# A change to a kernel

A Trainium2 kernel in Tile. Each change is traced through the code before it is run; then its result is given, and at the end why.

## The inputs

From the reference program:

~~~python
D_MODEL = 1024
BATCH = 1
SEQ = 512
DEPTH = 2
MIX_HALF = D_MODEL // 2
GMLP_GROUPS = 4
GMLP_DIM = MIX_HALF // GMLP_GROUPS
GMLP_CHUNK = 128
HGRN_HEADS = 4
HGRN_DK = 128
HGRN_DV = MIX_HALF // HGRN_HEADS
HGRN_CHUNK = 32
A_WIDTH = GMLP_GROUPS * GMLP_DIM
B_KWIDTH = HGRN_HEADS * HGRN_DK
B_VWIDTH = HGRN_HEADS * HGRN_DV
MIX_SPLITS = (A_WIDTH, A_WIDTH, B_KWIDTH, B_KWIDTH, B_VWIDTH, B_VWIDTH)
MIX_IN = 2 * A_WIDTH + 2 * B_KWIDTH + 2 * B_VWIDTH
MIX_OUT = A_WIDTH + B_VWIDTH
RWKV_HEAD = 64
RWKV_HEADS = D_MODEL // RWKV_HEAD
RWKV_DECAY_LORA = 64
RWKV_AAA_LORA = 64
RWKV_GATE_LORA = 128
D_FF = ((8 * D_MODEL // 3 + 127) // 128) * 128
N_EXPERTS = 8
TOP_K = 2
D_FF_EXPERT = D_FF // 2
N_EVEN = (DEPTH + 1) // 2
N_ODD = DEPTH // 2
RMS_EPS = 1e-6
LN_EPS = 1e-5
GN_EPS = 64e-5
F32 = jnp.float32
kernel_name = 'hybrid_gmlp_hgrn2_rwkv7_moe'
_first_inputs = setup_inputs
_narrow_inputs = setup_inputs
~~~

The reference program's inputs, by name, type and shape:

~~~text
x: float32 [1, 512, 1024]
norm_mix_g: float32 [2, 1024]
norm_ffn_g: float32 [2, 1024]
norm_out_g: float32 [1024]
mix_w_in: float32 [1, 1024, 3072]
mix_w_out: float32 [1, 1024, 1024]
gmlp_norm_g: float32 [1, 4, 128]
gmlp_w_s: float32 [1, 4, 128, 128]
gmlp_b_s: float32 [1, 4, 128]
hgrn_lb_logits: float32 [2, 512]
hgrn_onorm_g: float32 [1, 128]
ffn_w_gate: float32 [1, 1024, 2816]
ffn_w_up: float32 [1, 1024, 2816]
ffn_w_down: float32 [1, 2816, 1024]
rwkv_mix: float32 [1, 6, 1024]
rwkv_w_r: float32 [1, 1024, 1024]
rwkv_w_k: float32 [1, 1024, 1024]
rwkv_w_v: float32 [1, 1024, 1024]
rwkv_w_o: float32 [1, 1024, 1024]
rwkv_w0: float32 [1, 1024]
rwkv_w1: float32 [1, 1024, 64]
rwkv_w2: float32 [1, 64, 1024]
rwkv_a0: float32 [1, 1024]
rwkv_a1: float32 [1, 1024, 64]
rwkv_a2: float32 [1, 64, 1024]
rwkv_g1: float32 [1, 1024, 128]
rwkv_g2: float32 [1, 128, 1024]
rwkv_k_k: float32 [1, 1024]
rwkv_k_a: float32 [1, 1024]
rwkv_r_k: float32 [1, 16, 64]
rwkv_ln_g: float32 [1, 1024]
rwkv_ln_b: float32 [1, 1024]
moe_router: float32 [1, 1024, 8]
moe_router_b: float32 [1, 8]
moe_w_gate: float32 [1, 8, 1024, 1408]
moe_w_up: float32 [1, 8, 1024, 1408]
moe_w_down: float32 [1, 8, 1408, 1024]
~~~

## The kernel

This version passes the check below. Parts that the changes do not touch are left out, as marked.

~~~python
from contextlib import ExitStack
import numpy as np
import concourse.bass as bass
import concourse.tile as tile
from concourse import mybir
F32 = mybir.dt.float32
F32R = mybir.dt.float32r
F16 = mybir.dt.float16
BF16 = mybir.dt.bfloat16
U32 = mybir.dt.uint32
I32 = mybir.dt.int32
AF = mybir.ActivationFunctionType
OP = mybir.AluOpType
# ... lines 14 to 16 left out
KD = D // 128
NTT = T // 128
C = 64
NCH = T // C
# ... lines 21 to 77 left out
for _n, _w in (("g_mix0", 8), ("g_ffn0", 8), ("g_mix1", 8), ("g_ffn1", 8), ("g_out", 8),
               ("lb0", 4), ("lb1", 4), ("onorm", 1), ("gnorm", 4),
               ("mix", 48), ("w0", 8), ("a0", 8), ("k_k", 8), ("k_a", 8), ("r_k", 8)):
    VEC[_n] = slice(_o, _o + _w)
    _o += _w
class Trunk:
    def __init__(self, ctx, tc, I):
        self.ctx, self.tc, self.nc, self.I = ctx, tc, tc.nc, I
# ... lines 86 to 90 left out
        self.small = ctx.enter_context(tc.tile_pool(name="small", bufs=2))
# ... lines 92 to 104 left out
        self.ident = c.tile([128, 128], F32, name="ident")
        nc.gpsimd.affine_select(self.ident, self.ones, pattern=[[-1, 128]], base=0, channel_multiplier=1,
# ... lines 107 to 109 left out
        nc.vector.tensor_scalar(self.omm, mixv, -1.0, 1.0, op0=OP.mult, op1=OP.add)
        self.omka = c.tile([128, KD], F32, name="omka")
        nc.vector.tensor_scalar(self.omka, self.vec[:, VEC["k_a"]], -1.0, 1.0, op0=OP.mult, op1=OP.add)
        self.msk = c.tile([128, 2, C], F32, name="msk")
        nc.gpsimd.memset(self.msk, 1.0)
        self.ind2 = c.tile([128, 2], F32, name="ind2")
        nc.gpsimd.memset(self.ind2, 0.0)
        for q in range(2):
            nc.gpsimd.memset(self.ind2[q * 64:q * 64 + 64, q:q + 1], 1.0)
# ... lines 119 to 123 left out
        nc.vector.tensor_mul(self.indr, self.ind2[:, None, :].to_broadcast([128, KD, 2]),
                             self.vec[:, VEC["r_k"], None].to_broadcast([128, KD, 2]))
# ... lines 126 to 131 left out
        nc.tensor.transpose(pgm[:1, :128], gm[:, 0:1], self.ident)
# ... lines 133 to 141 left out
        nc.vector.tensor_scalar(sx, ip2, 512.0, None, op0=OP.mult)
        c1 = c.tile([128, 1], F32, name="c1")
        nc.vector.tensor_scalar(c1, p2, 2.0 ** -20, None, op0=OP.mult)
        isx = c.tile([128, 1], F32, name="isx")
        nc.vector.tensor_scalar(isx, p2, 2.0 ** -9, None, op0=OP.mult)
        c2 = c.tile([128, 1], F32, name="c2")
        nc.vector.tensor_scalar(c2, ip2, 2.0 ** -17, None, op0=OP.mult)
        cs = c.tile([128, 1], F32, name="cs")
        nc.vector.tensor_mul(cs, p2, p2)
        nc.vector.tensor_scalar(cs, cs, 2.0 ** -14, None, op0=OP.mult)
# ... lines 152 to 161 left out
    def ps(self):
        return self.psp.tile([128, 512], F32, name="ps")
# ... lines 164 to 180 left out
    def split(self, pool, src, name, bufs):
        nc = self.nc
        hi, lo = (pool.tile([128, T], F32R, name=name, bufs=2 * bufs) for _ in range(2))
# ... lines 184 to 186 left out
    def mm_w(self, ps, w, x, k0, ktot, order=None):
# ... lines 188 to 196 left out
    def mm_x(self, pss, src, x):
        nc = self.nc
        nb, nk = src.shape[0], src.shape[2]
        for b in range(nb):
            hi, lo = self.weight(src[b])
            for j in range(nk):
                k = b * nk + j
                xh, xl = x[k]
                for i, ps in enumerate(pss):
                    s = slice(i * 128, (i + 1) * 128)
# ... lines 207 to 217 left out
        ps = self.ps()
# ... lines 219 to 229 left out
    def bcast_rows(self, r, out=None):
        nc = self.nc
        rh = self.small.tile([128, NTT], F32R, name="rh")
        nc.vector.tensor_copy(rh, r)
        rl = self.small.tile([128, NTT], F32, name="rl")
        nc.vector.tensor_sub(rl, r, rh.bitcast(F32))
        ps = self.ps()
        for m, z in enumerate((rh.bitcast(F32), rl)):
            d = self.tmp.tile([128, T], F32R, name="tmp", bufs=5)
            for i in range(NTT):
                nc.vector.tensor_scalar(d[:, i * 128:(i + 1) * 128], self.ident, z[:, i:i + 1], None, op0=OP.mult)
# ... lines 241 to 245 left out
    def scaled(self, gname, k, pair):
# ... lines 247 to 249 left out
        self.nc.vector.scalar_tensor_tensor(lo, self.h[k], g, hi.bitcast(F32), op0=OP.mult, op1=OP.subtract)
        return hi, lo
    def next_pair(self):
        return [self.xgp.tile([128, T + 1], F32R, name="xg", bufs=2 * KD) for _ in range(2)]
    def even_mixer(self):
        nc, tc, I = self.nc, self.tc, self.I
        with ExitStack() as ctx:
# ... lines 257 to 259 left out
            for k in range(KD):
                xg.append(self.scaled("g_mix0", k, [p.tile([128, T], F32R, name="xg", bufs=2 * KD) for _ in range(2)]))
# ... lines 262 to 284 left out
            nc.vector.tensor_scalar(oml, lb, -1.0, 1.0, op0=OP.mult, op1=OP.add)
# ... lines 286 to 302 left out
            for hh in range(4):
# ... lines 304 to 306 left out
                nc.vector.tensor_scalar(f, f, oml[:, hh:hh + 1], lb[:, hh:hh + 1], op0=OP.mult, op1=OP.add)
                kk = p.tile([128, NCH, C], F32, name="kk", bufs=4)
                nc.vector.tensor_scalar(kk, f.rearrange("p (c s) -> p c s", c=NCH), -1.0, 1.0, op0=OP.mult, op1=OP.add)
                nc.scalar.activation(f, f, AF.Ln)
                b = self.t()
                nc.vector.tensor_tensor_scan(b, scanm.rearrange("p c s -> p (c s)"), f, 0.0, OP.mult, OP.add)
# ... lines 313 to 315 left out
                nc.vector.tensor_sub(bc3, b3, b3[:, :, C // 2 - 1:C // 2].to_broadcast([128, NCH, C]))
# ... lines 317 to 325 left out
                nc.vector.tensor_mul(k2, kk[:, :NCH - 1], ro[:, :NCH - 1, None].to_broadcast([128, NCH - 1, C]))
# ... lines 327 to 330 left out
            for hh in range(4):
                pq = self.ps()
                self.mm_w(pq, self.weight(I["w_q"][hh]), xg, 0, KD)
                q = self.t()
                nc.vector.tensor_mul(q, pq, rB)
                nc.scalar.activation(q, q, AF.Silu)
                nc.vector.tensor_mul(qd[hh], qd[hh], q.rearrange("p (c s) -> p c s", c=NCH))
            pi = [self.ps() for _ in range(NTT)]
# ... lines 339 to 345 left out
            for hp in range(2):
# ... lines 347 to 354 left out
                nc.vector.copy_predicated(ss, keep[:, None, None, :].to_broadcast([128, 2, NTT, C]).bitcast(U32), pss)
                sm += [ss[:, 0], ss[:, 1]]
            kst = []
            for hh in range(4):
                pt = self.ps().rearrange("p (i s) -> p i s", i=NTT)
                for i in range(NTT):
                    n = 2 if i < NTT - 1 else 1
                    nc.tensor.transpose(pt[:n * 64, i], ks[hh][:, 2 * i:2 * i + n].rearrange("p c s -> p (c s)"), self.ident)
                kt = p.tile([128, NTT, 128], F32, name="kst", bufs=4)
                nc.scalar.activation(kt[:, :NTT - 1], pt[:, :NTT - 1], AF.Copy)
                nc.scalar.activation(kt[:64, NTT - 1], pt[:64, NTT - 1], AF.Copy)
                kst.append(kt)
            po = [self.ps() for _ in range(NTT)]
            R = [None] * 4
# ... lines 369 to 376 left out
            for c in range(NCH):
# ... lines 378 to 382 left out
                for hh in range(4):
                    hs = slice(hh * 128, (hh + 1) * 128)
# ... lines 385 to 389 left out
                    if c < NCH - 1:
                        nc.tensor.matmul(pinc[:, hs], kst[hh][q0:q0 + 64, i], vc, start=True, stop=True)
                        rn = p.tile([128, 128], F32, name="R", bufs=8)
                        if c:
                            nc.vector.scalar_tensor_tensor(rn, R[hh], rho[hh][:, c:c + 1], pinc[:, hs],
                                                           op0=OP.mult, op1=OP.add)
                        else:
                            nc.vector.tensor_copy(rn, pinc[:, hs])
                        R[hh] = rn
# ... lines 399 to 409 left out
            nc.vector.tensor_scalar(ms, oss.rearrange("p i h -> p (i h)"), 1.0 / 128, None, op0=OP.mult)
            ro = self.rsqrt(ms, self.eps6, "orms")
            for i in range(NTT):
                for hh in range(4):
                    hs = slice(hh * 128, (hh + 1) * 128)
                    nc.vector.tensor_scalar(oz[i][:, hs], oz[i][:, hs], ro[:, i * 4 + hh:i * 4 + hh + 1], None, op0=OP.mult)
            pv = [self.ps() for _ in range(NTT)]
# ... lines 417 to 428 left out
            for i in range(NTT):
                for g in range(4):
                    gs = slice(g * 128, (g + 1) * 128)
                    nc.vector.tensor_scalar(vn[i][:, gs], vn[i][:, gs], mv[:, i * 4 + g, 0:1], rv[:, i * 4 + g:i * 4 + g + 1],
                                            op0=OP.subtract, op1=OP.mult)
            y = {}
            for hh in range(4):
# ... lines 436 to 440 left out
                pt = self.ps()
                for i in range(NTT):
                    nc.tensor.transpose(pt[:, i * 128:(i + 1) * 128], oz[i][:, hh * 128:(hh + 1) * 128], self.ident)
                m = self.t()
                nc.vector.scalar_tensor_tensor(m, pt, self.v("onorm"), z, op0=OP.mult, op1=OP.mult)
                y[4 + hh] = (self.split(p, m, "xg", KD))
            for g in range(4):
# ... lines 448 to 452 left out
                nc.vector.scalar_tensor_tensor(m.rearrange("p (i s) -> p i s", i=NTT),
                                               pm.rearrange("p (i s) -> p i s", i=NTT), self.v("gnorm", g),
                                               bs[:, g:g + 1, :].to_broadcast([128, NTT, 128]), op0=OP.mult, op1=OP.add)
# ... lines 456 to 474 left out
        nc, tc, I = self.nc, self.tc, self.I
# ... lines 476 to 504 left out
    def rwkv(self, hpool):
        nc, tc, I = self.nc, self.tc, self.I
# ... lines 507 to 514 left out
        s_xs, s_xn, s_kb, s_ca, s_xk = (ExitStack() for _ in range(5))
# ... lines 516 to 522 left out
        def lerp_w(src, groups, prev):
            raw = self.wp.tile([128, KD, 128], F32, name="wraw", bufs=3)
            nc.sync.dma_start(raw, src)
            for i, c0, c1 in groups:
                m = (mixv if prev else omm)[:, i * 8:i * 8 + 8]
                nc.gpsimd.tensor_mul(raw[:, :, c0:c1], raw[:, :, c0:c1], m[:, :, None].to_broadcast([128, KD, c1 - c0]))
# ... lines 529 to 532 left out
        def keep_rows(i):
            for b in range(2):
                pt = self.ps()
                for j in range(4):
                    nc.tensor.transpose(pt[:, j * 128:(j + 1) * 128], self.h[4 * b + j][:, i * 128:(i + 1) * 128], self.ident)
                t = xkp.tile([128, T + 1], F32R, name="xk", bufs=16).bitcast(F32)[:, :T]
                if b:
                    nc.scalar.activation(t, pt, AF.Copy)
                else:
                    nc.vector.tensor_copy(t, pt)
# ... lines 543 to 562 left out
            nc.vector.tensor_add(ts[0], ts[0], ts[1])
            return ts[0]
        rB = self.hp.tile([128, T + 1], F32, name="rB", bufs=1)
        nc.gpsimd.memset(rB[:, 0:1], 0.0)
        h1 = hidden_mm(first, 0)
        r = self.rms_stats(self.parts)
        h1 += hidden_mm(first, 1)
        self.bcast_rows(r, out=rB[:, 1:])
        t = hidden(h1)
        nc.scalar.activation(t[:64], t[:64], AF.Tanh)
        wa = xs()
        nc.scalar.activation(wa[0], t, AF.Copy)
        nc.vector.tensor_sub(wa[1], t, wa[0].bitcast(F32))
        second = [lerp_w(I["g1"], GG, prev) for prev in (0, 1)]
        h2 = hidden_mm(second, 0) + hidden_mm(second, 1)
        self.xgc.close()
        cap = pool(s_ca, "ca", Rt)
        scanm = cap.tile([128, NCH, C], F32, name="scanm")
        nc.gpsimd.memset(scanm, 1.0)
        nc.gpsimd.memset(scanm[:, :, 0:1], 0.0)
        xkp = pool(s_xk, "xk", Rt)
        xn = []
        for k in range(KD):
            t = xnp.tile([128, T + 1], F32, name="xn", bufs=KD)
# ... lines 587 to 603 stand in the diff
                nc.scalar.activation(t, xn[k][:, :T], AF.Copy, scale=self.v("mix", i * 8 + k))
            else:
                nc.vector.tensor_scalar(t, xn[k][:, :T], self.v("mix", i * 8 + k), None, op0=OP.mult)
            x = self.t()
            nc.vector.scalar_tensor_tensor(x, xn[k][:, 1:], omm[:, i * 8 + k:i * 8 + k + 1], t,
                                           op0=OP.mult, op1=OP.add)
            hi, lo = pair
            nc.scalar.activation(hi, x, AF.Copy)
            eng.tensor_sub(lo, x, hi.bitcast(F32))
            return hi, lo
        def stream(i, k):
            return mixed(i, k, xs())
        cum = [cap.tile([128, T], F32, name="cum", bufs=KD) for _ in range(KD)]
        al = {n: cap.tile([128, T], F32, name="al", bufs=KD) for n in range(KD)}
        ahead = stream(0, 0)
        hi2, lo2 = self.weight(I["wa2"])
        for n in range(KD):
            for q, dst, b in ((0, cum, "w0"), (1, al, "a0")):
                s = slice(64 * q, 64 * q + 64)
                p_ = self.ps()
                nc.tensor.matmul(p_, hi2[s, n], wa[0][s], start=True, stop=False)
                nc.tensor.matmul(p_, hi2[s, n], wa[1][s], start=False, stop=False)
                nc.tensor.matmul(p_, lo2[s, n], wa[0][s], start=False, stop=True)
                last = nc.scalar.activation(dst[n], p_, AF.Sigmoid, bias=self.v(b, n))
            nc.vector.tensor_tensor_scan(cum[n], scanm.rearrange("p c s -> p (c s)"), cum[n], 0.0, OP.mult, OP.add)
# ... lines 629 to 643 left out
        PE = rp.tile([128, KD, NCH], F32, name="pe")
        KBt = kbp.tile([128, KD, NTT, 4, C], F32, name="KB")
        KB = [KBt[:, n] for n in range(KD)]
        xk = []
        P = [z.rearrange("p (i e s) -> p i e s", i=NTT, e=2) for z in cum]
        RK = [rp.tile([128, NTT, 4, C], F32, name="RK", bufs=KD) for _ in range(KD)]
        pr = [self.ps() for _ in range(KD)]
        for k in range(KD):
            xh, xl = stream(0, k) if k else ahead
            hi, lo = (z[:, 0] for z in self.weight(I["w_rk"][k:k + 1].rearrange("k p c -> p k c")))
            for n in range(KD):
                s = slice(n * 128, (n + 1) * 128)
# ... lines 656 to 658 left out
            for j in ([], [], [], [0, 1], [2, 3], [4, 5], [6], [7])[k]:
                xk.append(mixed(2, j, [xkp.tile([128, T + 1], F32R, name="xk", bufs=16)[:, :T] for _ in range(2)]))
        for n in range(KD):
            ip = KB[n][:, :, 1:3].rearrange("p i e s -> p i (e s)")
            ex = after(nc.scalar.activation(ip, cum[n].rearrange("p (i s) -> p i s", i=NTT), AF.Exp, scale=DEC), last)
            ex = after(nc.scalar.activation(cum[n], cum[n], AF.Exp, scale=-DEC), last)
            nc.gpsimd.tensor_copy(PE[:, n], cum[n].rearrange("p (c s) -> p c s", c=NCH)[:, :, C - 1])
        for n in range(KD):
            nc.vector.tensor_mul(RK[n][:, :, 0:4:3], pr[n].rearrange("p (i e s) -> p i e s", i=NTT, e=2), P[n])
        bon = self.bon
        prods, rns = {}, {}
        def key1(n):
            kb, kk = KB[n], RK[n][:, :, 1:3].rearrange("p i e s -> p i (e s)")
            pk = self.ps()
            pk3 = pk.rearrange("p (i s) -> p i s", i=NTT)
            sq, t = self.t(), self.t()
            nc.scalar.activation(t, al[n], AF.Identity, scale=self.v("k_a", n), bias=omka[:, n:n + 1])
            mmk[n] = self.mm_w(pk, self.weight(I["w_k"][n]), xk, 0, KD)
            nc.scalar.activation(kk, pk3, AF.Copy, scale=self.v("k_k", n))
            nc.scalar.activation(sq.rearrange("p (i s) -> p i s", i=NTT), kk, AF.Square)
            hi, lo = xs()
            nc.scalar.activation(hi, sq, AF.Copy)
            nc.gpsimd.tensor_sub(lo, sq, hi.bitcast(F32))
            nc.vector.tensor_mul(t, t, pk)
# ... lines 683 to 701 stand in the diff
            for e in range(2):
                nc.gpsimd.tensor_mul(z[:, :, e], RK[n][:, :, 3 * e], KB[n][:, :, 3 * e])
            zs[n] = z.rearrange("p i e s -> p (i e s)")
        def bonus(n, pre):
            z = zs.pop(n)
            pq = self.ps()[:, :8].rearrange("p (i h) -> p i h", i=NTT)
            for i in range(NTT):
                after(nc.tensor.matmul(pq[:, i], z[:, i * 128:(i + 1) * 128], self.indr[:, n], start=True, stop=True), pre)
            nc.scalar.activation(bon[:, :, 2 * n:2 * n + 2], pq, AF.Copy)
        def key3(n):
            rn, kb, a = rns.pop(n), KB[n], al[n].rearrange("p (i s) -> p i s", i=NTT)
# ... lines 713 to 720 stand in the diff
            nc.vector.tensor_mul(RK[n][:, :, 1:3, 1:], RK[n][:, :, 1:3, 1:], P[n][:, :, :, :C - 1])
        def flip(c, hf):
            n4 = slice(hf * 4, hf * 4 + 4)
            s_ = self.t().rearrange("p (n t) -> p n t", n=4)
            blk = KBt[:, n4].rearrange("p n i e s -> p n (i e s)")[:, :, c * 128:(c + 1) * 128]
            if hf == 0 and c % 2:
                for j in range(4):
                    nc.scalar.activation(s_[:, j], blk[:, j], AF.Copy, scale=PE[:, 4 * hf + j, c:c + 1])
            else:
                nc.gpsimd.tensor_mul(s_, blk, PE[:, n4, c:c + 1].to_broadcast([128, 4, 128]))
            return s_
        def flop(c, hf, s_, kt=None, pre=None):
            pt = self.ps()
            for j in range(4):
                tr = nc.tensor.transpose(pt[:, j * 128:(j + 1) * 128], s_[:, j], self.ident)
                if pre is not None:
                    after(tr, pre)
            kt = kt or self.t()
            nc.scalar.activation(kt, pt, AF.Copy)
            nc.sync.dma_start(kbt_d[c, hf], kt)
        def v_mm(b, kp, pv, w, xs_):
            hi, lo = w
            for j in range(2):
                k = 2 * kp + j
                xh, xl = xs_[j]
                for i in range(NTT):
                    s = slice(i * 128, (i + 1) * 128)
                    for x, w_, st, sp in ((xh, hi, k == 0, False), (xh, lo, False, False), (xl, hi, False, k == KD - 1)):
                        last = nc.tensor.matmul(pv[i], x[:, s], w_[:, j], start=st, stop=sp)
# ... lines 750 to 759 left out
        def v_prep(k):
            if k < 2:
                pair = [cap.tile([128, T], F32R, name="al", bufs=KD) for _ in range(2)]
            elif k < 4:
                pair = [cap.tile([128, T], F32R, name="cum", bufs=KD) for _ in range(2)]
            else:
                pair = [xkp.tile([128, T + 1], F32R, name="xk", bufs=16)[:, :T] for _ in range(2)]
# ... lines 767 to 778 left out
        pv = [self.ps() for _ in range(NTT)]
# ... lines 780 to 815 left out
        BS = [[None] * NCH for _ in range(NH)]
        AK = [[None] * NTT for _ in range(NH)]
        NT, XA = [None] * 2, [None] * 2
        flat = "p i e s -> p (i e s)"
        AKt = {}
        for th in range(2):
            for hf in range(NH):
                for i in (2 * th, 2 * th + 1):
                    AKt[hf, i] = scp.tile([128, 4, 2, C], F32, name="ak", bufs=8)
        for th in range(2):
            XA[th] = [scp.tile([128, 2, 16, 32], F32, name="X", bufs=2), None]
        for th in range(2):
            XA[th][1] = scp.tile([128, 2, 16, 32], F32, name="A21", bufs=2)
        def scores(th):
            X, A21 = XA[th]
            for hf in range(NH):
                for c in range(4 * th, 4 * th + 4):
# ... lines 833 to 837 left out
                    nat = slice(64 * e, 64 * e + 64)
                    q0 = 64 * (1 - e)
                    lo, hi = slice(q0, q0 + 32), slice(q0 + 32, q0 + 64)
                    ps = [self.ps().rearrange("p (h t) -> p h t", h=4) for _ in range(2)]
                    for j in range(4):
                        for b in range(2):
                            q = slice(64 * b, 64 * b + 64)
                            blk = lambda z: z[hf * 4 + j].rearrange(flat)[q, c * 128:(c + 1) * 128]
                            nc.tensor.matmul(ps[b][:, j], blk(KB), blk(RK), start=True, stop=True)
                    hs = slice(hf * 8, hf * 8 + 8)
                    for b in range(2):
                        h_ = slice(hf * 8 + b, hf * 8 + 8, 2)
                        mb = msk[:, 0:1, :].to_broadcast([128, 4, C])
                        ma = msk[nat, 1:2, :].to_broadcast([64, 4, C])
# ... lines 852 to 854 left out
                        if th:
# ... lines 856 to 861 left out
                    if th:
# ... lines 863 to 871 left out
        def invert(th):
            X = XA[th][0].rearrange("p i h t -> p (i h) t")
            sq = lambda: xsp.tile([128, 32, 32], F32, name="xs", bufs=2)
            A = sq()
            nc.vector.transpose(A, X.rearrange("p n t -> p t n"))
            N = sq()
            nc.gpsimd.memset(N, 0.0)
            nc.gpsimd.memset(N.rearrange("p a b -> p (a b)")[:, 0:1024:33], -1.0)
            for j in range(31):
                m, w = 31 - j, j + 1
                t = A[:, :w, :m].rearrange("p b a -> p a b")
                nc.vector.tensor_mul(t, A[:, j + 1:, j:j + 1].to_broadcast([128, m, w]),
                                     N[:, j:j + 1, :w].to_broadcast([128, m, w]))
                nc.vector.tensor_sub(N[:, j + 1:, :w], N[:, j + 1:, :w], t)
                yield
            NTc = sq()
            nc.vector.transpose(NTc.rearrange("p n t -> p t n"), N)
            NNc = scp.tile([128, 32, 32], F32, name="X", bufs=2)
            inv_end[0] = nc.vector.transpose(NNc.rearrange("p n s -> p s n"), N.rearrange("p t s -> p s t"))
            NN[th] = NTc, NNc
            yield
        def run(g, n=99):
            for _ in range(n):
                if next(g, "end") == "end":
# ... lines 896 to 902 stand in the diff
                nc.scalar.activation(nt[b, :, 32:], NTc[b], AF.Copy)
                nc.vector.tensor_copy(nt[a, :, :32], NTc[a])
            NT[th] = nt
            A21 = XA[th][1].rearrange("p i h t -> p (i h) t")
            G = [self.t().rearrange("p (n s) -> p n s", n=16) for _ in range(2)]
            S_ = [(b, e) for b in range(2) for e in range(2)]
            part = {e: (slice(64 - 64 * e, 96 - 64 * e), slice(96 - 64 * e, 128 - 64 * e)) for e in range(2)}
            pg = {k: self.ps().rearrange("p (n s) -> p n s", n=16) for k in S_}
            for b, e in S_:
                lo, hi = part[e]
                for n in range(16):
                    nc.tensor.matmul(pg[b, e][hi, n], A21[lo, 16 * b + n], NNc[lo, 16 * b + n], start=True, stop=True)
                nc.scalar.activation(G[b][hi], pg[b, e][hi], AF.Copy)
            pm = {k: self.ps().rearrange("p (n s) -> p n s", n=16) for k in S_}
            for b, e in S_:
                lo, hi = part[e]
                for n in range(16):
                    nc.tensor.matmul(pm[b, e][lo, n], G[b][hi, n], nt[hi, 16 * b + n, 32:], start=True, stop=True)
                nc.scalar.activation(nt[lo, 16 * b:16 * b + 16, 32:], pm[b, e][lo], AF.Copy)
        pend = [(0, flip(0, 1))]
        for c, _ in enumerate(scores(0)):
            if c < NCH - 2:
                pend.append((c + 1, flip(c + 1, 1)))
            if pend:
                f, s_ = pend.pop(0)
                flop(f, 1, s_)
        inv = invert(0)
        pv = [self.ps() for _ in range(NTT)]
        pair = lambda: (lambda z: [z[:, 0], z[:, 1]])(xvp.tile([128, 2, T], F32R, name="xv", bufs=2))
        xv = [mixed(3, 0, pair()), mixed(3, 1, pair())]
        w = self.weight(I["w_vk"][1, 0])
        run(inv, 2)
        def v_next(kp):
            v_mm(1, kp, pv, vw.pop(), xv[2 * kp:2 * kp + 2])
            if kp < 3:
                for k in (2 * kp + 2, 2 * kp + 3):
                    xv.append(mixed(3, k, pair()))
                vw.append(self.weight(I["w_vk"][1, kp + 1]))
        vw = [w]
        for m, _ in enumerate(scores(1)):
            if m in (2, 5):
                v_next(m // 3)
            run(inv, 3)
        v_next(2)
        run(inv)
        inv = invert(1)
        run(inv, 4)
        v_next(3)
        v_out(1, pv, [self.t() for _ in range(NTT)])
        s_inv.close()
# ... lines 953 to 967 stand in the diff
            e, i = c % 2, c // 2
            nat, opp = slice(64 * e, 64 * e + 64), slice(64 * (1 - e), 64 * (1 - e) + 64)
            vu = sp.tile([128, 512], F32, name="vu", bufs=3)
            nc.sync.dma_start(vu[nat], v_d[c * 64:(c + 1) * 64, hf * 512:(hf + 1) * 512])
            kt = None
            if c < NCH - 1:
                kt = sp.tile([128, 512], F32, name="kt", bufs=3)
# ... lines 975 to 984 stand in the diff
                                 skip_group_check=True)
            z = self.t()
            nc.scalar.activation(z[opp], pyz[opp], AF.Copy)
            st[hf] = e, i, nat, opp, vu, kt, pyz, z
        def step2(hf, c):
            e, i, nat, opp, vu, kt, pyz, z = st[hf]
            pu = self.ps()
            for hd in range(8):
                hs = slice(hd * 64, hd * 64 + 64)
                nc.tensor.matmul(pu[opp, hs], NT[i // 2][opp, (i % 2) * 16 + hf * 8 + hd], z[opp, hs], start=True, stop=True)
            nc.scalar.activation(vu[opp], pu[opp], AF.Copy)
        def step3(hf, c):
            e, i, nat, opp, vu, kt, pyz, z = st[hf]
            if c == NCH - 1:
                return
            n4 = slice(hf * 4, hf * 4 + 4)
            pst = self.ps()[:, :256].rearrange("p (n v) -> p n v", n=4)
            for hd in range(8):
                j, q = divmod(hd, 2)
# ... lines 1004 to 1021 stand in the diff
                hs = slice(hd * 64, hd * 64 + 64)
                nc.tensor.matmul(pyz[nat, hs], BS[hf][c][:, hd], vu[:, hs], start=(c == 0 and hd == 0), stop=True,
                                 skip_group_check=True)
            if e == 0:
                if i < 2:
                    Y[i, hf] = sp.tile([128, 512], F32, name="Y", bufs=4)
                elif hf == 0:
                    z = xsp.tile([128, 2, 512], F32, name="xs", bufs=2)
                    Y[i, 0], Y[i, 1] = z[:, 0], z[:, 1]
            nc.scalar.activation(Y[i, hf][nat], pyz[nat], AF.Copy)
        def norm(i, hf):
            yf = Y[i, hf]
            y = yf.rearrange("p (h d) -> p h d", h=8)
            cs = slice(hf * 512, (hf + 1) * 512)
            v = self.t()
            nc.sync.dma_start(v, v_d[i * 128:(i + 1) * 128, cs])
            v3 = v.rearrange("p (h d) -> p h d", h=8)
            nc.gpsimd.tensor_mul(v3, v3, bon[:, i, hf * 8:hf * 8 + 8, None].to_broadcast([128, 8, 64]))
# ... lines 1040 to 1047 stand in the diff
            nc.vector.tensor_reduce(var, sq.rearrange("p (h d) -> p h d", h=8), axis=mybir.AxisListType.X, op=OP.add)
            nc.scalar.activation(var, var, AF.Sqrt, scale=1.0 / 64, bias=eps_gn[:, 0:1])
            nc.vector.reciprocal(var, var)
            nc.vector.tensor_mul(y, y, var[:, :, None].to_broadcast([128, 8, 64]))
            nc.gpsimd.tensor_mul(yf, yf, lng[:, cs])
            nc.vector.tensor_add(yf, yf, v)
            pg = self.ps()
            ts = slice(i * 128, (i + 1) * 128)
            w = [z[:, cs] for z in g2]
            nc.tensor.matmul(pg, gh[0][:, ts], w[0], start=True, stop=False)
            nc.tensor.matmul(pg, gh[0][:, ts], w[1], start=False, stop=False)
            nc.tensor.matmul(pg, gh[1][:, ts], w[0], start=False, stop=True)
            nc.vector.tensor_mul(yf, yf, pg)
        def steps(c):
            for f in (step1, step2, step3, step4):
                for hf in range(NH):
                    f(hf, c)
        def steps(c, g=None):
            for f in (step1, step2, step3, step4):
                for hf in range(NH):
                    f(hf, c)
                    if g:
                        run(g, 1)
        for c in range(4):
# ... lines 1072 to 1074 left out
        lng, lnb = (scp.tile([128, D], F32, name="X", bufs=2) for _ in range(2))
# ... lines 1076 to 1078 left out
        g2 = [scp.tile([128, D], F32R, name="A21", bufs=2) for _ in range(2)]
# ... lines 1080 to 1082 left out
        def half(a):
            out = []
            for m in range(KD // 2):
                pt = self.ps()
                for n in (2 * m, 2 * m + 1):
                    for i in range(2):
                        o = (n % 2) * 256 + i * 128
                        nc.tensor.transpose(pt[:, o:o + 128], Y[2 * a + i, n // 4][:, (n % 4) * 128:(n % 4 + 1) * 128],
                                            self.ident)
                hi, lo = (scp.tile([128, 2, 256], F32R, name="bs", bufs=16) for _ in range(2))
                src = pt.rearrange("p (n t) -> p n t", n=2)
                nc.scalar.activation(hi, src, AF.Copy)
                nc.vector.tensor_sub(lo, src, hi.bitcast(F32))
                out += [(hi[:, n], lo[:, n]) for n in range(2)]
            return out
        held, raws, yy = {}, {}, {}
        order = [(b, kp) for b in range(2) for kp in range(KD // 2)]
        def out_mm(hf, pss, done):
            for m, (b, kp) in enumerate(order[::-1] if hf else order):
                if not (hf and m < 2):
                    if not (hf and m < 3):
                        raws[b, kp] = self.raw_w(I["w_oo"][b, kp])
                    held[b, kp] = self.split_w(raws[b, kp], 2)
                hi, lo = held[b, kp]
                for j in range(2):
                    yh, yl = yy[hf][2 * kp + j]
                    first, last = m % 4 == 0 and j == 0, m % 4 == 3 and j == 1
                    for a in range(2):
                        s = slice(a * 128, a * 128 + 128)
                        for z, w, f, l in ((yh, hi, first, False), (yh, lo, False, False), (yl, hi, False, last)):
                            nc.tensor.matmul(pss[a][b], z[:, s], w[:, j], start=f, stop=l)
                if m % 4 == 3:
                    done(b)
# ... lines 1116 to 1122 stand in the diff
                for a in range(2):
                    nc.scalar.activation(P[:, a, b], A[a][b], AF.Copy)
                    if b == 0:
                        A[a][1] = self.ps()
            yy[0] = half(0)
            return out_mm(0, A, done)
        steps(4)
        norm(0, 0)
        norm(0, 1)
        steps(5)
        norm(1, 0)
        norm(1, 1)
        fill = None
        for f in (step1, step2, step3, step4):
            for hf in range(NH):
                f(hf, 6)
            if f is step3:
                fill = out0()
            elif fill:
                run(fill, 1)
        norm(2, 0)
        norm(2, 1)
        for f in (step1, step2, step4):
# ... lines 1146 to 1172 left out
    def moe(self, out, rw, stop=False):
        nc, tc, I = self.nc, self.tc, self.I
        ys_d = [tc.dram_tile([SLOTS, D // 2], F32, name=f"ys_d{b}") for b in range(2)]
        X = mybir.AxisListType.X
        L, Rt = "left", "right"
        st = ExitStack()
        def pool(name, side, **kw):
            return st.enter_context(tc.tile_pool(name=name, bufs=1, side=side, reuse_waits="tile", **kw))
# ... lines 1181 to 1184 left out
        banks = lambda n: [self.ps() for _ in range(n)]
# ... lines 1186 to 1190 left out
        ht = [kp.tile([128, D], F32, name="ht", bufs=NTT) for _ in range(NTT)]
# ... lines 1192 to 1195 left out
        nc.vector.tensor_mul(gr, gr, self.vec[:, VEC["g_ffn1"]][:, :, None].to_broadcast([128, KD, NE]))
# ... lines 1197 to 1224 left out
        def logits(hf, a, b, src, last):
# ... lines 1226 to 1237 left out
            X = self.ps()
            for j in range(4):
                nc.tensor.transpose(X[:, j * 128:(j + 1) * 128], hs[:, j * 128:(j + 1) * 128], self.ident)
# ... lines 1241 to 1245 left out
            for j in range(4):
                nc.tensor.matmul(Z[:, a * NE:(a + 1) * NE], t[:, j * 128:(j + 1) * 128], gr[:, 4 * b + j],
                                 start=(first and j == 0), stop=(last and j == 3), skip_group_check=True)
        def route(hf):
            h2 = slice(2 * hf, 2 * hf + 2)
# ... lines 1251 to 1255 left out
            nc.vector.tensor_scalar(rs[:, h2], rk[:, h2], sx[:, 0:1], None, op0=OP.mult)
            def rows16(a):
                i = 2 * hf + a
                t = p.tile([128, D], F32, name="r4", bufs=2)
                ins = nc.vector.scalar_tensor_tensor(t, ht[i], rs[:, i:i + 1], gB, op0=OP.mult, op1=OP.mult)
# ... lines 1261 to 1266 left out
            for a in range(2):
                i = 2 * hf + a
                nc.vector.scalar_tensor_tensor(Lg[:, i], Z[:, a * NE:(a + 1) * NE], rk[:, i:i + 1], rb, op0=OP.mult, op1=OP.add)
# ... lines 1270 to 1272 left out
            for k in range(2):
                nc.vector.tensor_tensor(oh[:, h2, k], i2[:, h2, k:k + 1].to_broadcast([128, 2, NE]),
                                        io8[:, None, :].to_broadcast([128, 2, NE]), op=OP.is_equal)
            chosen = nc.vector.tensor_add(sel[:, h2], oh[:, h2, 0], oh[:, h2, 1])
            pin(rows16(1), chosen)
            for a in range(2):
                i = 2 * hf + a
                q = Z[:, 64 + a * NE:64 + (a + 1) * NE]
                for b in range(i):
                    nc.tensor.matmul(q, oneb, sel[:, b], start=(b == 0), stop=False, skip_group_check=True)
                nc.tensor.matmul(q, tri, sel[:, i], start=(i == 0), stop=True, skip_group_check=True)
            if hf:
                for i in range(NTT):
                    nc.tensor.matmul(Z[:, 128:128 + NE], oneb, sel[:, i], start=(i == 0), stop=(i == NTT - 1),
                                     skip_group_check=True)
            pp = Z[:, 64:64 + 2 * NE].rearrange("p (a e) -> p a e", a=2)
            nc.vector.tensor_scalar(posm[:, h2], sel[:, h2], -1024.0, 1024.0, op0=OP.mult, op1=OP.add)
# ... lines 1290 to 1292 left out
            nc.vector.tensor_reduce(pos[:, h2], po2[:, h2], axis=X, op=OP.add)
# ... lines 1294 to 1332 left out
        tiles, at = [], 0
# ... lines 1334 to 1347 left out
        def gather(e):
# ... lines 1349 to 1353 left out
            for g in range(6):
                m = min(3, 2 * KD - 3 * g)
                ps = self.ps()
                for j in range(m):
                    a, k = divmod(3 * g + j, KD)
# ... lines 1359 to 1380 left out
        nc.vector.tensor_scalar(wgt[:, :, 0], wgt[:, :, 1], 1.0, None, op0=OP.add)
        nc.vector.reciprocal(wgt[:, :, 0], wgt[:, :, 0])
        nc.vector.tensor_mul(wgt[:, :, 1], wgt[:, :, 1], wgt[:, :, 0])
        two = small("two", 2, NTT, 2)
        nc.vector.tensor_scalar(two[:, 0], pos, float(CAP - 1), None, op0=OP.min)
        nc.vector.scalar_tensor_tensor(two[:, 0], i2, float(CAP), two[:, 0], op0=OP.mult, op1=OP.add)
        nc.vector.tensor_scalar(two[:, 1], ovf, -1.0, 1.0, op0=OP.mult, op1=OP.add)
        nc.vector.tensor_mul(two[:, 1], two[:, 1], wgt)
        nc.vector.tensor_scalar(two[:, 1], two[:, 1], cs[:, 0:1], None, op0=OP.mult)
# ... lines 1390 to 1393 left out
        nc.vector.tensor_mul(dif, dif, swp[:, None, :].to_broadcast([128, 2, NTT]))
# ... lines 1395 to 1405 left out
        nc.scalar.activation(id16, self.ident, AF.Copy)
# ... lines 1407 to 1409 left out
        def prepare(j):
# ... lines 1411 to 1417 left out
            low = nc.vector.scalar_tensor_tensor(w[:, 1], raw, 2048.0, w[:, 0], op0=OP.mult, op1=OP.subtract)
# ... lines 1419 to 1433 left out
        def emit_rows(e, b):
            done = []
            for j, (s, n) in enumerate(tiles):
                if e * CAP < s + n <= (e + 1) * CAP:
                    pt = self.ps()
                    for z in range(4):
                        nc.tensor.transpose(pt[:n, z * 128:(z + 1) * 128], YT[j][:, 4 * b + z, :n], self.ident)
                    if e == NE - 1 and b:
                        yh, yl = (spare(F32R) for _ in range(2))
                        nc.scalar.activation(yh[:n], pt[:n], AF.Copy)
                        nc.vector.tensor_sub(yl[:n], pt[:n], yh[:n].bitcast(F32))
# ... lines 1445 to 1447 left out
                    nc.scalar.activation(yr[:n], pt[:n], AF.Copy)
# ... lines 1449 to 1462 left out
        def last(i, b, t):
# ... lines 1464 to 1467 left out
            else:
                nc.vector.tensor_scalar(fss[:, i, :1], fss[:, i, :1], 1.0 / D, 1e-6, op0=OP.mult, op1=OP.add)
# ... lines 1470 to 1476 left out
        def combine(t, i, b, w, pre=None):
            hs = ht[i][:, b * 512:(b + 1) * 512]
            op = nc.vector.scalar_tensor_tensor(hs, t, w, hs, op0=OP.mult, op1=OP.add)
# ... lines 1480 to 1485 left out
        def rows(u_op):
# ... lines 1487 to 1489 left out
            for _ in range(2):
# ... lines 1491 to 1493 left out
        for e in range(NE):
            xe = xes.pop(e)
            hh = q.tile([128, 2, FF, CAP], F16, name="hh", bufs=2)
            for f in range(FF):
# ... lines 1498 to 1506 left out
                u_op = nc.vector.scalar_tensor_tensor(u, ps[1], c2[:, 0:1], g, op0=OP.mult, op1=OP.mult)
# ... lines 1508 to 1515 left out
            for j in range(KD * FF):
                n, f = divmod(j, FF)
# ... lines 1518 to 1533 left out
    def finish(self, ht, fss, oB, out, i, zo=None):
# ... lines 1535 to 1538 left out
        for b in (1, 0):
            hs = slice(b * 512, (b + 1) * 512)
# ... lines 1541 to 1543 left out
            else:
                nc.vector.scalar_tensor_tensor(o, ht[:, hs], r[:, 0:1], oB[:, hs], op0=OP.mult, op1=OP.mult)
            nc.sync.dma_start(out[i * 128:(i + 1) * 128, hs], o)
    def overflow(self, ht, oh, wgt, ovf, cnti, x16, isx, oB, out):
        nc, tc, I = self.nc, self.tc, self.I
        top = nc.values_load(cnti[0:1, NE:NE + 1], min_val=0, max_val=T)
        with tc.If(top > CAP):
            with tc.tile_pool(name="over", bufs=1, side="left") as p:
# ... lines 1552 to 1555 left out
                nc.vector.tensor_mul(go, oh[:, :, 0], g2[:, :, 0:1].to_broadcast([128, NTT, NE]))
                nc.vector.tensor_mul(tm, oh[:, :, 1], g2[:, :, 1:2].to_broadcast([128, NTT, NE]))
                nc.vector.tensor_add(go, go, tm)
                xg = [p.tile([128, T], F32, name="xg", bufs=KD) for _ in range(KD)]
                for i in range(NTT):
                    t = p.tile([128, D], F32, name="r4", bufs=2)
                    nc.vector.tensor_add(t, x16[i][:, 0], x16[i][:, 1])
                    for k in range(KD):
                        pt = self.ps()[:, :128]
                        nc.tensor.transpose(pt, t[:, k * 128:(k + 1) * 128], self.ident)
                        nc.vector.tensor_scalar(xg[k][:, i * 128:(i + 1) * 128], pt, isx[:, 0:1], None, op0=OP.mult)
# ... lines 1567 to 1571 left out
                for i in range(NTT):
# ... lines 1573 to 1575 left out
                    nc.vector.tensor_scalar(fss[:, i, :1], fss[:, i, :1], 1.0 / D, 1e-6, op0=OP.mult, op1=OP.add)
                    self.finish(ht[i], fss[:, i], oB, out, i)
    def over_expert(self, e, p, xg, go, ht):
        nc, I = self.nc, self.I
# ... lines 1580 to 1592 left out
        po = [[self.ps() for _ in range(2)] for _ in range(NTT)]
        for f in range(FF):
            w = p.tile([128, D], F32, name="od", bufs=2)
            for n in range(KD):
                b, j = divmod(n * FF + f, 8)
# ... lines 1598 to 1602 left out
        for i in range(NTT):
            for b in range(2):
                s = slice(b * 512, (b + 1) * 512)
                nc.vector.scalar_tensor_tensor(ht[i][:, s], po[i][b], go[:, i, e:e + 1], ht[i][:, s],
                                               op0=OP.mult, op1=OP.add)
def trunk(tc, I, out, stages=("mix", "ffn", "rwkv", "moe")):
# ... lines 1609 to 1648 left out
~~~

## The check

Each version is built for the chip and then run in the instruction-level simulator with its race detector on. The run must end, and the outputs must be finite and agree with the reference within bounds. A version can fail by a data race, a semaphore race, a deadlock, NaN or inf, wrong values, a read of memory that it has not written, or a refusal by the build. The simulator fills memory that was never written with NaN and refuses most reads of bytes that still belong to an earlier tile. Tile gives a tile its slot at its first write; tiles of one tag take their slots in the order in which the code first writes them, while other ready work may be reordered; a deadlock over slots is found when the kernel is built. The race detector takes semaphore waits and drains, with what follows from them, as order. Queue order serves between TensorE's matmuls and transposes, except in the row-tile case below; on another engine it does not order a compute instruction's write after an earlier compute instruction's read, whatever the distance. It also counts as data races, when nothing orders them, two engines on one PSUM bank and 32-partition quadrant, reads included; two matmuls from different row tiles of one tiling mode into one bank and quadrant; and two Pool instructions in which different Q7 cores both read or both write the same 16 partitions, the cores being counted from each operand's start partition. A wait on an engine's compute instruction covers its earlier compute instructions. Most reads of SBUF or PSUM bytes last written under another tensor's name are refused, padding included.

## Change 1, to the kernel above

~~~diff
--- before.py
+++ after.py
@@ -587,17 +587,18 @@
             nc.gpsimd.memset(t[:, 0:1], 0.0)
             nc.vector.scalar_tensor_tensor(t[:, 1:], self.h[k], self.v("g_mix1", k), rB[:, 1:], op0=OP.mult, op1=OP.mult)
             xn.append(t)
-        ind8 = cap.tile([128, NTT, 8], F32R, name="ind8")
-        sel8 = cap.tile([8, NTT, 128], F32R, name="sel8")
+        ind8 = cap.tile([128, NTT, 40], F32R, name="ind8")
+        sel8 = cap.tile([40, NTT, 128], F32R, name="sel8")
         wide = self.t()
         nc.gpsimd.memset(wide, 0.0)
         for i in range(NTT):
-            nc.gpsimd.tensor_copy(wide[:, 10 * i:10 * i + 2], self.ind2)
-        nc.gpsimd.tensor_copy(ind8.rearrange("p i h -> p (i h)"), wide[:, :32])
+            for o in (0, 32):
+                nc.gpsimd.tensor_copy(wide[:, 42 * i + o:42 * i + o + 2], self.ind2)
+        nc.gpsimd.tensor_copy(ind8.rearrange("p i h -> p (i h)"), wide[:, :160])
         pt = self.ps()
         for i in range(NTT):
-            nc.tensor.transpose(pt[:8, i * 128:(i + 1) * 128], wide[:, 8 * i:8 * i + 8], self.ident)
-        nc.scalar.activation(sel8.rearrange("p i c -> p (i c)"), pt[:8], AF.Copy)
+            nc.tensor.transpose(pt[:40, i * 128:(i + 1) * 128], wide[:, 40 * i:40 * i + 40], self.ident)
+        nc.scalar.activation(sel8.rearrange("p i c -> p (i c)"), pt[:40], AF.Copy)
         def mixed(i, k, pair, eng=nc.gpsimd):
             t = self.t()
             if i == 3:
@@ -683,19 +684,19 @@
             nc.vector.tensor_mul(kb[:, :, 0:4:3], t.rearrange("p (i e s) -> p i e s", i=NTT, e=2), kb[:, :, 1:3])
             prods[n] = hi, lo
         def key2(n):
-            pq = self.ps()[:8, :128]
+            pq = self.ps()[:40, :128]
             for m, z in enumerate(prods.pop(n)):
                 for i in range(NTT):
                     nc.tensor.matmul(pq, ind8[:, i], z[:, i * 128:(i + 1) * 128], start=(m + i == 0),
                                      stop=(m == 1 and i == NTT - 1))
-            rn = cap.tile([8, 128], F32, name="rn", bufs=2)
+            rn = cap.tile([40, 128], F32, name="rn", bufs=2)
             nc.vector.tensor_scalar(rn, pq, 1e-24, None, op0=OP.max)
             after(nc.scalar.activation(rn, rn, AF.Sqrt), ex)
             nc.vector.reciprocal(rn, rn)
-            rh, rl = (cap.tile([8, 128], F32R, name="rr", bufs=4) for _ in range(2))
-            nc.vector.tensor_copy(rh, rn)
-            nc.vector.tensor_sub(rl, rn, rh.bitcast(F32))
-            rns[n] = rh, rl
+            rr = cap.tile([40, 128], F32R, name="rr", bufs=2)
+            nc.vector.tensor_copy(rr, rn)
+            nc.vector.tensor_sub(rr[32:40], rn[32:40], rr[32:40].bitcast(F32))
+            rns[n] = rr
         zs, mmk = {}, {}
         def bonus_z(n):
             z = self.t().rearrange("p (i e s) -> p i e s", i=NTT, e=2)
@@ -713,8 +714,7 @@
             kk = RK[n][:, :, 1:3].rearrange("p i e s -> p i (e s)")
             pb = self.ps()
             for i in range(NTT):
-                for m in range(2):
-                    nc.tensor.matmul(pb[:, i * 128:(i + 1) * 128], sel8[:, i], rn[m], start=(m == 0), stop=(m == 1))
+                nc.tensor.matmul(pb[:, i * 128:(i + 1) * 128], sel8[:, i], rn, start=True, stop=True)
             nc.vector.tensor_mul(kk, kk, pb.rearrange("p (i s) -> p i s", i=NTT))
             (nc.gpsimd if n < KD - 2 else nc.vector).tensor_mul(a, a, kk)
             nc.vector.tensor_mul(kb[:, :, 1:3], kb[:, :, 1:3], al[n].rearrange("p (i e s) -> p i e s", i=NTT, e=2))
@@ -896,7 +896,7 @@
                     return
         def merge(th):
             NTc, NNc = NN[th]
-            nt = ntp.tile([128, 32, 64], F32, name="nt", bufs=2)
+            nt = nts[th]
             for q in range(2):
                 a, b = slice(64 * q, 64 * q + 32), slice(64 * q + 32, 64 * q + 64)
                 nc.gpsimd.memset(nt[b, :, :32], 0.0)
@@ -953,15 +953,14 @@
         s_kb.close()
         s_xn.close()
         ntp = pool(s_sc, "nt", L)
+        ntp.tile([128, 256], F32, name="gap")
+        nts = [ntp.tile([128, 32, 64], F32, name=f"nt{th}", bufs=1) for th in (1, 0)][::-1]
         merge(0)
         run(inv, 2)
         s_s = ExitStack()
         sp = s_s.enter_context(tc.tile_pool(name="scan", bufs=1, side=Rt, reuse_waits="tile"))
         Y = {}
-        Sb = [sp.tile([128, KD, 128], F32, name="S", bufs=2) for _ in range(2)]
-        for j in range(2):
-            for q in range(2):
-                nc.gpsimd.memset(Sb[j][64 * q:64 * q + 64, :, 64 - 64 * q:128 - 64 * q], 0.0)
+        Sb = [sp.tile([128, KD, 64], F32, name="S", bufs=2) for _ in range(2)]
         SP = [[None] * NCH for _ in range(NH)]
         st = {}
         def step1(hf, c):
@@ -975,10 +974,11 @@
                 nc.sync.dma_start(kt, kbt_d[c, hf])
             pyz = self.ps()
             if c:
-                for j in range(4):
-                    n = hf * 4 + j
-                    nc.tensor.matmul(pyz[:, j * 128:(j + 1) * 128], RK[n].rearrange(flat)[:, c * 128:(c + 1) * 128],
-                                     Sb[(c - 1) % 2][:, n], start=(j == 0), stop=False, skip_group_check=True)
+                for hd in range(8):
+                    n, q = divmod(hf * 8 + hd, 2)
+                    d = slice(64 * q, 64 * q + 64)
+                    nc.tensor.matmul(pyz[:, hd * 64:hd * 64 + 64], RK[n].rearrange(flat)[d, c * 128:(c + 1) * 128],
+                                     Sb[(c - 1) % 2][d, n], start=(hd == 0), stop=False, skip_group_check=True)
             for hd in range(8):
                 hs = slice(hd * 64, hd * 64 + 64)
                 nc.tensor.matmul(pyz[opp, hs], AK[hf][i][nat, hd], vu[nat, hs], start=(c == 0 and hd == 0), stop=False,
@@ -1004,18 +1004,13 @@
                 nc.tensor.matmul(pst[64 * q:64 * q + 64, j], kt[:, hd * 64:hd * 64 + 64], vu[:, hd * 64:hd * 64 + 64],
                                  start=True, stop=True)
             S = Sb[c % 2]
-            for q in range(2):
-                d = slice(64 * q, 64 * q + 64)
-                o = S[d, n4, d]
-                if c:
-                    nc.vector.tensor_add(o, pst[d], SP[hf][c][d])
-                else:
-                    nc.vector.tensor_copy(o, pst[d])
+            if c:
+                nc.vector.tensor_add(S[:, n4], pst, SP[hf][c])
+            else:
+                nc.vector.tensor_copy(S[:, n4], pst)
             if c < NCH - 2:
                 s_ = SP[hf][c + 1] = sp.tile([128, 4, 64], F32, name="SP", bufs=2)
-                for q in range(2):
-                    d = slice(64 * q, 64 * q + 64)
-                    nc.gpsimd.tensor_mul(s_[d], S[d, n4, d], PE[d, n4, c + 1:c + 2].to_broadcast([64, 4, 64]))
+                nc.gpsimd.tensor_mul(s_, S[:, n4], PE[:, n4, c + 1:c + 2].to_broadcast([128, 4, 64]))
         def step4(hf, c):
             e, i, nat, opp, vu, kt, pyz, z = st[hf]
             for hd in range(8):
@@ -1040,8 +1035,8 @@
             nc.gpsimd.tensor_add(v, v, lnb[:, cs])
             st_ = self.small.tile([128, 8], F32, name="gst")
             after(nc.vector.tensor_reduce(st_, y, axis=mybir.AxisListType.X, op=OP.add), inv_end[0])
-            nc.vector.tensor_scalar(st_, st_, 1.0 / 64, None, op0=OP.mult)
-            nc.vector.tensor_sub(y, y, st_[:, :, None].to_broadcast([128, 8, 64]))
+            nc.vector.scalar_tensor_tensor(y, st_[:, :, None].to_broadcast([128, 8, 64]), -1.0 / 64, y,
+                                           op0=OP.mult, op1=OP.add)
             var = self.small.tile([128, 8], F32, name="gvar")
             sq = self.t()
             nc.scalar.activation(sq, yf, AF.Square)
@@ -1116,7 +1111,7 @@
                 yield m
         part = {}
         def out0():
-            P = ntp.tile([128, 2, 2, 512], F32, name="nt", bufs=2)
+            P = ntp.tile([128, 2, 2, 512], F32, name="nt0", bufs=1)
             part[0] = [[P[:, a, b] for b in range(2)] for a in range(2)]
             A = [[self.ps(), None], [self.ps(), None]]
             def done(b):
~~~

### Trace

1. The hunks, in order.
- H1: `ind8` grows to [128, 4, 40] and `sel8` to [40, 4, 128] in pool `cap`. `wide` gets two copies of `ind2` per `i`. The transposes write `pt[:40]`.
- H2: `pq` becomes [40, 128], tag `rn` becomes [40, 128], and tag `rr` becomes one tile with bufs=2 holding hi in rows 0-7 and lo in rows 32-39.
- H3: `key3` issues one matmul per `i` over 40 rows into `pb`.
- H4: `merge` takes `nts[th]`.
- H5: adds an unused tile `gap` and tags `nt1`, `nt0` (bufs=1). `Sb` shrinks to [128, 8, 64] and loses its memsets.
- H6: `step1` reads the state with eight 64-row matmuls into `pyz` instead of four 128-row ones.
- H7: `step3` writes `S` and `SP` over 128 partitions in one instruction each.
- H8: the mean subtraction in `norm` is fused.
- H9: `P` takes tag `nt0`.

2. H1. The copies land at columns 42i+o: 0 and 32 for i=0, 42 and 74 for i=1, 126 and 158 for i=3. Block i starts at 40i, so the local columns are 2i and 32+2i: 0/32, 2/34, 6/38. The last byte written is column 159, inside `wide[:, :160]`, and `nc.gpsimd.memset(wide, 0.0)` wrote the rest. Do the Pool copies cross Q7 cores? Both operands start at partition 0 and span 128, so each core keeps its 16 partitions. Each transpose takes [128, 40] and writes [40, 128], four of them filling 512 columns of one bank. `sel8` is written whole before `key3` reads it.

3. H2. `pq` rows 0-7 and 32-39 hold the same sums; rows 8-31 get 0 from the zero columns of `ind8`. `start=(m + i == 0)` covers quadrants 0 and 1 of the bank, and the other seven matmuls add. Do the zero rows give inf? `OP.max` with 1e-24, Sqrt and reciprocal give 1e12, finite. `tensor_copy(rr, rn)` writes all 40 rows. The subtraction has output and both inputs starting at partition 32, so the two SBUF inputs share a quadrant. The in-place operand is the identical pattern.

4. H3. `pb[c, t]` sums `sel8[r, i, c] * rr[r, t]` over 40 rows. Rows 2i, 2i+1 bring hi, rows 32+2i, 33+2i bring lo, and rows 8-31 bring 0 × 1e12 = 0. The value equals the old hi + lo. Slots: the old tag held 4 slots for two tiles per call, the new holds 2 for one, so two calls stay live either way. The lines calling `key2` and `key3` are left out.

5. H4, H5, H9. The list is built for th = 1, 0 and reversed, so `nts[0]` is tag `nt0` and `nts[1]` is tag `nt1`, 32×64×4 = 8192 bytes each, the same 16 KiB as before. `P` is 2×2×512×4 = 8192 bytes and waits for the release of `nts[0]`. Can that deadlock? `NT[i // 2]` with index 0 is read by `step2` for c = 0..3 only (i = 0, 1), and `out0` comes during c = 6, so the release lies before it. `gap` is never written, and a slot is given at first write; it adds at most 1 KiB while tag `S` shrinks from 2×4096 to 2×2048 bytes. The total cannot be formed from the printed lines.

6. H7. `pst` is [128, 4, 64]; matmul hd writes partitions 64q.., column group j. All eight start with `start=True, stop=True`, nothing accumulates, and together they fill both halves for j = 0..3. `S[:, n4]` is [128, 4, 64] and matches. At c=0 both `hf` write `Sb[0]`; at c=1 `step1` reads `Sb[0][d, n]`, fully written, so the removed memsets guarded only off-diagonal blocks that no longer exist. `SP[hf][1]` is written at c=0 and read at c=1; the last is written at c=5 (`c < NCH - 2`) and read at c=6. The add has one PSUM input and one SBUF input, which is legal. The Pool multiply has all operands at partition 0.

7. H8. `(st_ × -1/64) + y` equals `y - st_/64`. Both SBUF inputs start at partition 0 and the scalar is an immediate. The result differs at most by rounding.

8. H6, indices. The line reads `n, q = divmod(hf * 8 + hd, 2)`. For hf=0: hd=0 gives n=0, q=0; hd=1 gives n=0, q=1; hd=7 gives n=3, q=1. For hf=1, hd=0 gives n=4. The old columns for pair j were j×128 + 64q + v, which is hd×64 + v. The arithmetic is therefore the same as the block-diagonal product.

9. H6, written-bits. `start=(hd == 0)` writes 128 partitions, so it clears the bits of the whole bank on all four quadrants. Matmuls hd=1..7 find clear bits and overwrite their own columns. The `AK` and `BS` matmuls then add where bits are set. Values are right if the matmuls do not collide.

10. H6, row tiles. Do these matmuls share a bank and quadrant from different row tiles? The Trainium skill, "TensorE: Matmul & The Clock Gate", states that the row tile follows the start partition of `lhsT` and `rhs`. Trip c=1, hf=0:
- hd=0: operands `RK[0][0:64, 128:256]`, `Sb[0][0:64, 0]`, row tile at 0, output `pyz[:, 0:64]`.
- hd=1: operands `RK[0][64:128, 128:256]`, `Sb[0][64:128, 0]`, row tile at 64, output `pyz[:, 64:128]`.
- hd=2 returns to row 0, and hd=7 ends at row 64.
Both have K=64 and M=128, one tiling mode. `pyz = self.ps()` is [128, 512] fp32, 2 KiB, one bank, and each output spans partitions 0-127, all four quadrants. The Trainium skill, "PSUM — Partial Sum Buffer", states that different row tiles may not access one bank at once, that software must synchronise them, and that disjoint columns do not help.

11. What orders hd=0 and hd=1? They are adjacent on TensorE. Tile gives two TensorE instructions queue order only, which does not serve across row tiles, and the printed loop adds no `after`, drain or wait. Their inputs come from VectorE, and a wait on that engine says nothing about completion of matmul hd=0. The old loop used 128-row operands, a single row tile. The unchanged code keeps such pairs apart: `scores` writes `ps[b]` for `q = slice(64 * b, 64 * b + 64)`, one PSUM tile per row half. The new loop puts both halves into `pyz`, so the pair is unordered on every trip from c=1 to c=7. `skip_group_check=True` concerns the accumulation group and adds no ordering.

12. Weighing. Steps 2-9 close on printed lines; the space total and the calls to `key2`/`key3` are not printed, and growth there is small. Step 11 leaves one fault that is present on every schedule: matmuls from row tiles 0 and 64 of one tiling mode write one bank and the same quadrants with queue order alone. It is first met in `step1(0, 1)` at hd=0 and hd=1. The forecast is a data race reported on the bank of `pyz`.

Verdict before the run: it fails with a data race (chance of passing: 7 in 100).

### Result

The version failed with a data race.

~~~text
PsumBankConflict: PSUM bank conflict (core 0): PE WRITE(ps_6988) and the earlier PE WRITE(ps_6988) both use PSUM bank 4, partitions 0-31, and nothing orders them: the earlier instruction is PE instruction #3801 and engine PE is only synchronized with PE instructions through #3776. PSUM collision: two Tensor Engine matmuls from different row tiles (stationary operands at SBUF partitions 0 and 64, tiling mode 64x128) write the same PSUM bank quadrant (partitions 0-127 and 0-127) without ordering. The PE array runs different row tiles of one tiling mode concurrently; on trn2 this is NRT error 1004 (PSUM_COLLISION) at 4 or more fp32 columns per matmul and silently wrong sums at 1-2 columns.
Prior Instruction I-6989 :  PE Matmult wait:S[DVE_49]>=767 out=[dt.float32@ps_6988_set:[[512, 128], [1, 64]]] in=[dt.float32@S_6872_set:[[512, 64], [1, 64]], dt.float32@RK_4700_set+128:[[1024, 64], [1, 128]]] start_tensor_calc=True stop_tensor_calc=False tile_size=(64, 128) tile_position=(0, 0) 
Current Instruction I-6990 :  PE Matmult out=[dt.float32@ps_6988_set+64:[[512, 128], [1, 64]]] in=[dt.float32@S_6872_set+32768:[[512, 64], [1, 64]], dt.float32@RK_4700_set+65664:[[1024, 64], [1, 128]]] start_tensor_calc=False stop_tensor_calc=False tile_size=(64, 128) tile_position=(64, 0) 
~~~

## Trying a fix

Steps 10 and 11 found it: I-6989 and I-6990, mode 64x128, write ps_6988 in bank 4 from row tiles 0 and 64 with no order. A repair can give each row half its own bank, as scores does, through steps 1 to 4.

~~~diff
--- before.py
+++ after.py
@@ -973,17 +973,18 @@
                 kt = sp.tile([128, 512], F32, name="kt", bufs=3)
                 nc.sync.dma_start(kt, kbt_d[c, hf])
-            pyz = self.ps()
+            pyz = [self.ps()[:, :256].rearrange("p (j v) -> p j v", j=4) for _ in range(2)]
             if c:
                 for hd in range(8):
                     n, q = divmod(hf * 8 + hd, 2)
                     d = slice(64 * q, 64 * q + 64)
-                    nc.tensor.matmul(pyz[:, hd * 64:hd * 64 + 64], RK[n].rearrange(flat)[d, c * 128:(c + 1) * 128],
-                                     Sb[(c - 1) % 2][d, n], start=(hd == 0), stop=False, skip_group_check=True)
+                    nc.tensor.matmul(pyz[q][:, hd // 2], RK[n].rearrange(flat)[d, c * 128:(c + 1) * 128],
+                                     Sb[(c - 1) % 2][d, n], start=(hd < 2), stop=False, skip_group_check=True)
             for hd in range(8):
                 hs = slice(hd * 64, hd * 64 + 64)
-                nc.tensor.matmul(pyz[opp, hs], AK[hf][i][nat, hd], vu[nat, hs], start=(c == 0 and hd == 0), stop=False,
-                                 skip_group_check=True)
+                nc.tensor.matmul(pyz[hd % 2][opp, hd // 2], AK[hf][i][nat, hd], vu[nat, hs], start=(c == 0 and hd < 2),
+                                 stop=False, skip_group_check=True)
             z = self.t()
-            nc.scalar.activation(z[opp], pyz[opp], AF.Copy)
+            for q in range(2):
+                nc.scalar.activation(z.rearrange("p (j q v) -> p j q v", q=2, v=64)[opp, :, q], pyz[q][opp], AF.Copy)
             st[hf] = e, i, nat, opp, vu, kt, pyz, z
         def step2(hf, c):
@@ -1016,6 +1017,6 @@
             for hd in range(8):
                 hs = slice(hd * 64, hd * 64 + 64)
-                nc.tensor.matmul(pyz[nat, hs], BS[hf][c][:, hd], vu[:, hs], start=(c == 0 and hd == 0), stop=True,
-                                 skip_group_check=True)
+                nc.tensor.matmul(pyz[hd % 2][nat, hd // 2], BS[hf][c][:, hd], vu[:, hs], start=(c == 0 and hd < 2),
+                                 stop=True, skip_group_check=True)
             if e == 0:
                 if i < 2:
@@ -1024,5 +1025,6 @@
                     z = xsp.tile([128, 2, 512], F32, name="xs", bufs=2)
                     Y[i, 0], Y[i, 1] = z[:, 0], z[:, 1]
-            nc.scalar.activation(Y[i, hf][nat], pyz[nat], AF.Copy)
+            for q in range(2):
+                nc.scalar.activation(Y[i, hf].rearrange("p (j q v) -> p j q v", q=2, v=64)[nat, :, q], pyz[q][nat], AF.Copy)
         def norm(i, hf):
             yf = Y[i, hf]
~~~

Even and odd heads get separate banks, so row tiles 0 and 64 of mode 64x128 never share one; the AK matmuls that follow are of another mode. Each bank's first matmul clears its own bits. Both halves keep four banks live instead of two; with two accumulators of out0 and one rolling tile that makes seven of likely eight. Left-out lines around the last chunk could need more. A later fault hidden by the first is the other risk. Chance of passing: 77 in 100.

The patched version passed the check.

The run confirms the split by row half and, with outputs within bounds, the compact `Sb`, at least in the simulator (the patched version was not run on a chip). It cures the fault: no wait is added, and the two row tiles write different banks. Separate banks were one repair and not the only one: an explicit order between the matmuls of the two row halves would also meet the rule. It gives up PSUM room, two `pyz` banks per `hf` where one served, and doubles the copies to `z` and `Y`. The other hunks passed together, none tested alone.

## Why change 1 failed

The rule stands in the message and in the Trainium skill, "PSUM — Partial Sum Buffer", which agree: different row tiles of one tiling mode may not write one bank and quadrant at once, and software must order them. Before the change, four matmuls over all 128 rows left a single row tile for the state. The 64-row `AK` matmuls all take `nat` within one call.

A chip would be harmed: with 64 fp32 columns per matmul, both sources give error 1004 (not run on a chip).

The trace in hindsight. Steps 10 and 11 decided it, and the failing run bore them out.

Step 4 rested on left-out calls to `key2` and `key3`; step 5 could not form the space total. The failing version built and ran into `step1`, so neither space nor slots refused it. The patched version keeps `ind8`, `sel8`, `rr`, `gap`, `nt0` and the fused mean, which settles steps 2-5 and 7 for the simulator. It also keeps the [128, KD, 64] state and the 128-partition writes of step 6, so their values were run to a comparison and passed. The index arithmetic of step 8 holds for the operands; only the banks and columns of the outputs moved. The trace named no second fault, and the runs showed none.

To carry over. When a 128-row matmul is split into 64-row matmuls, list each operand's start partition and each output's bank and quadrants. Matmuls of one tiling mode from different row tiles, such as those at partitions 0 and 64, that would write one bank and quadrant need different banks or quadrants, a single row tile, or an explicit order, even with disjoint columns.
